# A change to a kernel

A Trainium2 kernel in Tile. Each change is traced through the code before it is run; then its result is given, and at the end why.

## The inputs

From the reference program:

~~~python
D_MODEL = 1024
BATCH = 1
SEQ = 512
DEPTH = 1
CHUNK = 64
N_LEFT_CHUNKS = 8
BAND = (N_LEFT_CHUNKS + 1) * CHUNK
ATT_HEADS = 8
ATT_HEAD_DIM = 64
D_ATT = ATT_HEADS * ATT_HEAD_DIM
D_CONV = D_MODEL // 2
CONV_WIDTH = 3
MAX_REL = 128
N_REL = 2 * MAX_REL + 1
EPS = 1e-6
NEG_BIG = -1e30
IN_SIZES = (D_ATT, D_ATT, D_ATT, D_ATT, D_CONV, D_CONV, D_CONV, D_CONV, D_MODEL, D_MODEL)
IN_COLS = sum(IN_SIZES)
IN_SPLITS = tuple(int(s) for s in np.cumsum(IN_SIZES)[:-1])
DEPTH_2 = 2
HEAD_DIM = 128
N_HEADS_A = 4
A_WIDTH = N_HEADS_A * HEAD_DIM
IDX_HEADS = 8
IDX_DIM = 64
IDX_TOPK_MAX = 256
N_HEADS_B = 4
GLA_DK = 64
GLA_DV = 128
GLA_GATE_RANK = 16
GLA_TAU = 16.0
B_WIDTH = N_HEADS_B * GLA_DV
N_HEADS_C = 8
C_WIDTH = N_HEADS_C * HEAD_DIM
SB_QBLOCK = 128
ROPE_THETA = 500000.0
ROPE_FRACTION = 4
D_FF = 4 * D_MODEL
N_EVEN = (DEPTH_2 + 1) // 2
N_ODD = DEPTH_2 // 2
AB_PROJ = sum(AB_SIZES)
_drawn_inputs = setup_inputs
def setup_inputs(seed=0):
    out = dict(first_inputs(seed))
    for name, value in second_inputs(seed + 1).items():
        if name != "x":
            out[name + "_2"] = value
    return out
def setup_inputs(seed=0):
    import zlib
    import numpy as np
    out = dict(_drawn_inputs(seed))
    spreads = {}
    factors = {'rel_bias': 4.642,
     'conv_b': 4.54,
     'gq_a_2': 8.0,
     'gk_a_2': 8.0,
     'b_gate_2': 2.978,
     'g_gla_2': 6.639,
     'gq_c_2': 8.0,
     'gk_c_2': 8.0}
    for name, (base, spread) in spreads.items():
        noise = np.random.default_rng([zlib.crc32(name.encode()), seed]).standard_normal(out[name].shape)
        drawn = base * np.exp(spread * noise) if base else spread * noise
        out[name] = __import__('jax').numpy.asarray(drawn.astype(out[name].dtype))
    for name, factor in factors.items():
        out[name] = (out[name] * factor).astype(out[name].dtype)
    return out
~~~

## The kernel

This version passes the check below. Parts that the changes do not touch are left out, as marked.

~~~python
from contextlib import ExitStack
import numpy as np
import concourse.bass as bass
import concourse.tile as tile
from concourse import mybir
from concourse.masks import make_identity
F32 = mybir.dt.float32
F32R = mybir.dt.float32r
U8 = mybir.dt.uint8
I32 = mybir.dt.int32
AF = mybir.ActivationFunctionType
ALU = mybir.AluOpType
AX = mybir.AxisListType
P = 128
T = 512
NT = T // P
D = 1024
KD = D // P
# ... lines 19 to 31 left out
BANKS = {"mm": 4, "S0": 1, "S1": 1, "pT": 1, "acc": 1}
def body(tc, A, out, dbg=None):
    nc = tc.nc
    ACT, DVE, PE, POOL = nc.scalar, nc.vector, nc.tensor, nc.gpsimd
    with ExitStack() as es:
        fp = es.enter_context(tc.tile_pool(name="fill", bufs=1))
        wp = es.enter_context(tc.tile_pool(name="w", bufs=1))
        sp = es.enter_context(tc.tile_pool(name="slots", bufs=1))
        cp = es.enter_context(tc.tile_pool(name="const", bufs=1))
        tp = es.enter_context(tc.tile_pool(name="tiny", bufs=1))
        pp = es.enter_context(tc.tile_pool(name="ps", bufs=1, space=bass.MemoryType.PSUM))
# ... lines 43 to 48 left out
        def slot(name, dt=F32, tag="s"):
            return sp.tile([P, T], dt, tag=tag, bufs=SLOTS[tag], name=uid(name))
        def psum(name, tag="mm", shape=(P, T)):
            return pp.tile(list(shape), F32, tag=tag, bufs=BANKS[tag], name=uid(name))
        def tiny(name, n=16, tag="t16", bufs=24):
# ... lines 54 to 82 left out
        ps = psum("warm", "acc")
# ... lines 84 to 106 left out
        def split(src, scale=None, tag="s", cols=slice(0, T)):
# ... lines 108 to 120 left out
        def split_w(raw, w, pieces=1):
            kd = raw.shape[1]
            hi = wp.tile([P, kd, w], F32R, tag="whi", bufs=3, name=uid("whi"))
# ... lines 124 to 131 left out
        def load_raw(kd, w, *parts, pieces=1):
            raw = wp.tile([P, kd, w], F32, tag="raw", bufs=2, name=uid("raw"))
            for dst, view in parts:
                v = view.rearrange("(k p) c -> p k c", p=P)
                n = kd // pieces
                for k in range(0, kd, n):
                    nc.sync.dma_start(raw[:, k:k + n, dst:dst + view.shape[1]], v[:, k:k + n, :])
            return raw
        pending = []
        def later(f):
            pending.append(f)
# ... lines 143 to 156 left out
        def weave(gen, every=1, delay=1, name=""):
            lanes.append([gen, every, delay, name])
# ... lines 159 to 169 left out
        def drain(gen):
            for _ in gen:
                pass
# ... lines 173 to 182 left out
        def fm_tile(hi, lo, mt, xs, evac, i):
            kd = len(xs)
            ps = psum("fm")
# ... lines 186 to 195 left out
        def proj_fm(W, r0, c0, ncols, xs, evac):
            kd = len(xs)
            w = 1024 // kd
            for ch in range(0, ncols, 2 * w):
                cw = min(2 * w, ncols - ch)
                raw = load_raw(kd, cw, (0, W[r0:r0 + kd * P, c0 + ch:c0 + ch + cw]))
                for hf in range(0, cw, w):
                    hi, lo = split_w(raw[:, :, hf:hf + w], w)
                    for mt in range(0, w, P):
                        fm_tile(hi, lo, mt, xs, evac, (ch + hf + mt) // P)
                        yield
        def proj_tok(W, r0, c0, xs, evac, tts=range(NT), pieces=1):
            kd = len(xs)
            pss = {tt: psum("tk") for tt in tts}
            for k0 in range(0, kd, 4):
                raw = load_raw(4, 512, (0, W[r0 + k0 * P:r0 + (k0 + 4) * P, c0:c0 + 512]), pieces=pieces)
                for k2 in range(0, 4, 2):
                    hi, lo = split_w(raw[:, k2:k2 + 2, :], 512, 2 if pieces > 1 and k0 + k2 == 0 else 1)
                    for j in range(2):
                        k = k0 + k2 + j
                        for tt in tts:
                            xh = xs[k][0][:, tt * P:(tt + 1) * P]
                            xl = xs[k][1][:, tt * P:(tt + 1) * P]
                            ps = pss[tt]
                            PE.matmul(ps, xh, hi[:, j, :], start=k == 0, stop=False)
                            PE.matmul(ps, xh, lo[:, j, :], start=False, stop=False)
                            last = PE.matmul(ps, xl, hi[:, j, :], start=False, stop=k == kd - 1)
                            tick(last)
                    run_pending(last)
                    if k < kd - 1:
                        yield
            for tt in tts:
                with first():
                    evac(tt, pss[tt])
            yield
        class SumSq:
            def __init__(self):
                self.acc = slot("ssq")
                self.n = 0
            def add(self, x, scale=1.0):
                if self.n == 0:
                    ACT.activation(self.acc, x, AF.Square, scale=scale)
                else:
                    sq = slot("sq", tag="sq")
                    ACT.activation(sq, x, AF.Square, scale=scale)
# ... lines 241 to 248 stand in the diff
        def bcast(c4, name, tag="mm"):
            ps = psum("bc", tag)
            for tt in range(NT):
                PE.transpose(ps[:, tt * P:(tt + 1) * P], c4[:, tt:tt + 1].to_broadcast([P, P]), ident)
            t_ = slot(name)
            ACT.activation(t_, ps, AF.Copy)
            return t_
        def transposed(srcs, tag="pT"):
            ps = psum("tr", tag)
            for j, s_ in srcs:
                PE.transpose(ps[:, j * P:(j + 1) * P], s_, ident)
            return ps
        def blk(t_, j):
            return t_[:, j * P:(j + 1) * P]
        def transpose_blocks(s, kmax, eng):
            ps = transposed([(kb, blk(s, kb)) for kb in range(kmax // P)])
            t_ = slot("pTs", tag="pTs")
            if eng is ACT:
                ACT.activation(t_[:, :kmax], ps[:, :kmax], AF.Copy)
            else:
                DVE.tensor_copy(t_[:, :kmax], ps[:, :kmax])
            return t_
        r0 = cp.tile([P, NT], F32, name="r0")
        sq0 = slot("sq0", tag="att")
        xu, xn, xf = [None] * KD, [None] * KD, [None] * KD
        def load_step(k):
            ps = transposed([(tt, blk(xblk[k], tt)) for tt in range(NT)], ("S0", "S1", "pT", "acc")[k % 4])
            t_ = "x" if k < 4 else "o"
            hi, lo = slot("hi", F32R, t_), slot("lo", F32R, t_)
            act = ACT.activation(hi, ps, AF.Copy, scale=col("norm_g", k))
            DVE.scalar_tensor_tensor(lo, ps, col("norm_g", k), hi.bitcast(F32), op0=ALU.mult, op1=ALU.subtract)
            xu[k] = hi, lo
            xf[k] = slot("xf")
            ACT.activation(xf[k], ps, AF.Copy)
            with tc.issue_after(act.ins):
                if k == 0:
# ... lines 285 to 290 left out
        def norm_steps():
            for k in range(2, KD):
                load_x(k)
            for k in range(2, KD):
                with first():
                    load_step(k)
                yield
# ... lines 298 to 300 left out
            yield 16
            r0b = box["r0b"] = bcast(r0, "r0b", "acc")
            for k in range(KD):
                DVE.tensor_tensor(xf[k], xf[k], r0b, op=ALU.mult)
                xn[k] = split(xf[k], col("norm_g", k))
                yield 2
        W = A["w_in"]
        box = {}
        vtok = [None] * NT
        def ev_v(tt, ps):
            vtok[tt] = slot("vtok")
            box["v"] = ACT.activation(vtok[tt], ps, AF.Copy, scale=r0[:, tt:tt + 1])
# ... lines 313 to 315 left out
        def ev_q(i, ps):
            q = slot("q", tag="sq")
            DVE.scalar_tensor_tensor(q, ps, 0.125, box["r0b"], op0=ALU.mult, op1=ALU.mult)
# ... lines 319 to 329 left out
        weave(norm_steps(), 3, 2)
        gen = proj_tok(W, 0, 1024, xu, ev_v, pieces=4)
        with tc.issue_after(act[0].ins):
            next(gen)
        drain(gen)
        drain(proj_fm(W, 0, 0, 512, xu, ev_q))
        finish_lanes()
        drain(proj_fm(W, 0, 512, 512, xn, ev_k))
        with tc.issue_after(box["v"].ins):
# ... lines 339 to 353 left out
            NRB = rb.shape[1]
# ... lines 355 to 367 left out
        def band_attention():
            units = [(tt, h) for tt in range(NT) for h in range(8)]
            st, pts, pa, sums = {}, {}, {}, {}
            for i in range(len(units) + 3):
                if i < len(units):
# ... lines 373 to 376 left out
                    ps = psum("S", f"S{h % 2}")
                    scores(ps[:, :kmax], [blk(q_, tt) for q_ in qT[h // 2]], [k_[:, :kmax] for k_ in kz[h]])
                    near = min(kmax, 256)
                    s = st[i] = slot("S", tag="Ss")
# ... lines 381 to 393 left out
                if 0 <= i - 2 < len(units):
                    pts[i - 2] = transpose_blocks(st.pop(i - 2), (units[i - 2][0] + 1) * P, ACT if i % 2 else DVE)
                if 0 <= i - 3:
                    tt, h = units[i - 3]
                    pT = pts.pop(i - 3)
                    if h == 0:
                        pa[tt] = psum("pa", "acc")
                    for kb in range(tt + 1):
                        PE.matmul(pa[tt][:, h * 64:(h + 1) * 64], blk(pT, kb), vtok[kb][:, h * 64:(h + 1) * 64],
# ... lines 403 to 410 left out
                yield
        weave(band_attention(), 3, 2)
# ... lines 413 to 416 left out
        def ev_u(i, ps):
            cu = tp.tile([P, T + 2], F32, tag="R", bufs=2, name=uid("cu"))
# ... lines 419 to 422 left out
            DVE.scalar_tensor_tensor(a, cu[:, 1:T + 1], col("conv_w", 4 + i), a, op0=ALU.mult, op1=ALU.add)
            DVE.scalar_tensor_tensor(a, cu[:, 0:T], col("conv_w", i), a, op0=ALU.mult, op1=ALU.add)
# ... lines 425 to 427 left out
        drain(proj_fm(W, 0, 2560, 512, xn, ev_gc))
        drain(proj_fm(W, 0, 3072, 512, xn, ev_u))
        drain(proj_fm(W, 0, 2048, 512, xn, ev_gb))
# ... lines 431 to 440 left out
        def ev_za(i, ps):
# ... lines 442 to 446 left out
            later(f)
        drain(proj_fm(W, 0, 3584, 512, xn, ev_zc))
        finish_lanes()
        dump("att", att)
        drain(proj_fm(W, 0, 1536, 512, xn, ev_za))
        mx = [None] * KD
        xT = [None] * KD
        for c in range(4):
            ga, gv = {}, {}
            def ev_ga(i, ps, ga=ga, tag="go"):
                ga[i] = slot("ga", tag=tag)
                ACT.activation(ga[i], ps, AF.Sigmoid)
            def ev_ya(i, ps, ga=ga):
                DVE.tensor_tensor(ga[i], ps, ga[i], op=ALU.mult)
            def ev_yc(i, ps, ga=ga, gv=gv, c=c):
                DVE.tensor_tensor(gv[i], ps, gv[i], op=ALU.mult)
                DVE.tensor_tensor(ga[i], ga[i], gv[i], op=ALU.add)
                mx[2 * c + i] = split(ga[i])
            drain(proj_fm(W, 0, 4096 + 256 * c, 256, xn, ev_ga))
            drain(proj_fm(W, 0, 5120 + 256 * c, 256, xn, lambda i, ps, gv=gv: ev_ga(i, ps, gv, "isc")))
            drain(proj_fm(A["w_att_out"], 0, 256 * c, 256, atx, ev_ya))
            drain(proj_fm(A["w_conv_out"], 0, 256 * c, 256, cvx, ev_yc))
        def load_xT(k):
            xr = slot("xr", tag="g")
            nc.scalar.dma_start(xr.rearrange("p (t d) -> p t d", t=NT),
                                xin[:, k * P:(k + 1) * P].rearrange("(t p) d -> p t d", p=P))
            def f():
                ps = transposed([(tt, blk(xr, tt)) for tt in range(NT)])
                xT[k] = slot("xT", tag="x")
                ACT.activation(xT[k], ps, AF.Copy)
            later(f)
        load_xT(0)
        load_xT(1)
        s1, s2 = SumSq(), SumSq()
        x1, nx = [None] * KD, [None] * KD
        R1 = cp.tile([P, NT], F32, name="R1")
# ... lines 483 to 489 stand in the diff
            DVE.tensor_tensor(q2, q2, p2, op=ALU.mult)
            R2 = tiny("R2", NT)
# ... lines 492 to 499 stand in the diff
                dump("x2", x2)
            later(f)
        def ev_x1(i, ps):
            DVE.tensor_tensor(xT[i], ps, xT[i], op=ALU.add)
            x1[i] = xT[i]
            nx[i] = split(x1[i], gg[:, i:i + 1])
            s1.add(x1[i])
            s2.add(x1[i], col("gf", i))
            if i + 2 < KD:
                load_xT(i + 2)
            if i == KD - 1:
                later(block1_scales)
        drain(proj_fm(A["w_out"], 0, 0, 1024, mx, ev_x1))
        W = A["w_in_ab"]
        ISQ = float(P) ** -0.5
        def rope(v, nh, tab, tt, half):
            vv = heads(v, nh)[:, :, 0:2 * half].rearrange("p h (a b) -> p h a b", a=2)
            cs = tab[:, tt, 0, :].rearrange("p (a b) -> p a b", a=2)[:, None, :, :].to_broadcast([P, nh, 2, half])
            sn = tab[:, tt, 1, :].rearrange("p (a b) -> p a b", a=2)[:, None, :, :].to_broadcast([P, nh, 2, half])
            t1 = tp.tile([P, nh, 2, half], F32, tag="rope", bufs=4, name=uid("rp"))
            t2 = tp.tile([P, nh, 2, half], F32, tag="rope", bufs=4, name=uid("rp"))
            POOL.tensor_tensor(t1, vv, cs, op=ALU.mult)
            POOL.tensor_tensor(t2, vv[:, :, ::-1, :], sn, op=ALU.mult)
            POOL.tensor_tensor(vv, t1, t2, op=ALU.add)
        def to_fm(tiles, tts, res, name, scale=1.0, tag="s", parts=False, banks=("pT",)):
            lo, hi = min(tts) * P, (max(tts) + 1) * P
            for i in range(4):
                ps = transposed([(tt, blk(tiles[tt], i)) for tt in tts], banks[i % len(banks)])
                if parts:
                    res[i] = split(ps, tag=tag, cols=slice(lo, hi))
                else:
                    res[i] = slot(name, tag=tag)
                    ACT.activation(res[i][:, lo:hi], ps[:, lo:hi], AF.Copy, scale=scale)
                yield
        iq, iqT = {}, [None] * 4
        def ev_iq(tt, ps):
            iq[tt] = slot("iq", tag="go")
# ... lines 537 to 544 stand in the diff
        sm = slot("sm", tag="isc")
        smv = heads(sm)
        wab = cp.tile([P, NT, 8], F32, name="wab")
        wsg = cp.tile([P, NT, 8], F32, name="wsg")
        ik2 = slot("ik2", tag="isc")
        ikT = []
        def small1():
            ps = transposed([(tt, blk(smf, tt)) for tt in range(NT)])
            ACT.activation(sm, ps, AF.Copy)
            DVE.tensor_scalar(wsg, smv[:, :, 64:72], 0.0, 2.0, op0=ALU.is_ge, op1=ALU.mult)
            DVE.tensor_scalar(wsg, wsg, 1.0, None, op0=ALU.subtract)
            DVE.scalar_tensor_tensor(wab, smv[:, :, 64:72], 0.125 * 8.0 ** -0.5, wsg, op0=ALU.mult, op1=ALU.mult)
            d = heads(ik2)
            POOL.tensor_copy(d[:, :, 0:64], smv[:, :, 0:64])
            rot = d[:, :, 0:16].rearrange("p t (a b) -> p t a b", a=2)
            cs, sn = (ropeI[:, :, j, :].rearrange("p t (a b) -> p t a b", a=2) for j in range(2))
            t1, t2 = (tp.tile([P, NT, 2, 8], F32, tag="rope", bufs=4, name=uid("rp")) for _ in range(2))
            POOL.tensor_tensor(t1, rot, cs, op=ALU.mult)
# ... lines 563 to 569 stand in the diff
                r = slice(64 * j, 64 * j + 64)
                pad_rows(hi.bitcast(F32), j)
                pad_rows(lo.bitcast(F32), j)
                ACT.activation(hi[r, :], ps[r, :], AF.Copy)
                DVE.tensor_tensor(lo[r, :], ps[r, :], hi[r, :].bitcast(F32), op=ALU.subtract)
                ikT.append((hi, lo))
        Bc = []
        def gates():
            abs_, mns = [], []
            for hp in range(2):
                pg = psum("pg", f"S{1 - hp}")
                PE.matmul(pg, blk(wgu, hp), smf, start=True, stop=True)
                ab = slot("ab", tag="g")
                ACT.activation(ab, pg, AF.Abs, bias=col("b_gate", hp))
                mn = slot("mn", tag="g")
                DVE.tensor_scalar(mn, pg, col("b_gate", hp), 0.0, op0=ALU.add, op1=ALU.min)
                abs_.append(ab)
                mns.append(mn)
            yield
            for ab in abs_:
                ACT.activation(ab, ab, AF.Exp, scale=-1.0)
            yield
            for ab, mn in zip(abs_, mns):
                ACT.activation(ab, ab, AF.Ln, bias=1.0)
                POOL.tensor_tensor(mn, mn, ab, op=ALU.subtract)
            yield
            for mn in mns:
                b = slot("Bc")
                for tt in range(NT):
# ... lines 599 to 608 stand in the diff
            DVE.scalar_tensor_tensor(qb[i], ps, 0.125, box["t0b"], op0=ALU.mult, op1=ALU.mult)
# ... lines 610 to 617 stand in the diff
        negm = [n0]
        SIDE = ("S0", "S1", "acc")
        def index_scores():
            n = 0
            for tt in (1, 2, 3):
                kmax = (tt + 1) * P
                acc = slot("isc", tag="isc")
                negm.append(acc)
                for h in range(8):
                    ps = psum("is", SIDE[n % 3])
                    n += 1
                    scores(ps[:, :kmax], [blk(q_, tt) for q_ in iqT[h // 2]], [k_[:, :kmax] for k_ in ikT[h % 2]])
                    rl = slot("rl", tag="Ss")
                    ACT.activation(rl[:, :kmax], ps[:, :kmax], AF.Relu, scale=wab[:, tt, h:h + 1])
                    if h == 0:
                        DVE.tensor_scalar(acc[:, :kmax], rl[:, :kmax], wsg[:, tt, h:h + 1], None, op0=ALU.mult)
                    else:
                        DVE.scalar_tensor_tensor(acc[:, :kmax], rl[:, :kmax], wsg[:, tt, h:h + 1], acc[:, :kmax],
                                                 op0=ALU.mult, op1=ALU.add)
                    yield
                POOL.memset(acc[0:64, kmax - 64:kmax], -1e38)
                if tt == 1:
                    weave(best_keys(), 2, 2, "keys")
        def best_keys():
            for tt in (1, 2, 3):
                kmax = (tt + 1) * P
                while len(negm) <= tt + (tt < 3):
                    yield
                acc = negm[tt]
                for r_ in range(16):
                    m8 = tp.tile([P, 8], F32, tag="m8", bufs=4, name=uid("m8"))
                    DVE.max(out=m8, in_=acc[:, :kmax])
# ... lines 650 to 655 stand in the diff
                res[tt] = slot(name, tag=tag)
                ACT.activation(res[tt], ps, AF.Copy, scale=scale[:, tt:tt + 1])
            return res, ev
        def gained(gofs, name):
            t_ = cp.tile([P, NT, 2, 32], F32, name=name)
            g_ = gab[:, gofs:gofs + 32]
            POOL.tensor_tensor(t_[:, :, 0, :], ropeA[:, :, 0, :], g_[:, None, :].to_broadcast([P, NT, 32]), op=ALU.mult)
            for j in range(2):
                POOL.tensor_tensor(t_[:, :, 1, 16 * j:16 * j + 16], ropeA[:, :, 1, 16 * j:16 * j + 16],
                                   g_[:, None, 16 - 16 * j:32 - 16 * j].to_broadcast([P, NT, 16]), op=ALU.mult)
            return t_
        def qk_side(c0, tab, gcol, post, name, banks):
            raw_, res = [None] * NT, [None] * NT
            ssq = cp.tile([P, NT, 4], F32, name=name + "_ss")
            def ev(tt, ps):
                raw_[tt] = slot(name, tag="go")
                ACT.activation(raw_[tt], ps, AF.Copy, scale=T0[:, tt:tt + 1])
                sq = slot("sq", tag="sq")
                if name == "ka":
                    for h in range(4):
                        ACT.activation(blk(sq, h), blk(raw_[tt], h), AF.Square, accum_out=ssq[:, tt, h:h + 1])
                else:
                    ACT.activation(sq, raw_[tt], AF.Square)
                    DVE.reduce_sum(ssq[:, tt, :], heads(sq), axis=AX.X)
                rope(raw_[tt], 4, tab, tt, 16)
                if tt < NT - 1:
                    return
                rs_ = cp.tile([P, NT * 4], F32, name=name + "_rs")
                mean_rsqrt(rs_, ssq.rearrange("p t h -> p (t h)"), NT * 4, P)
                if post != 1.0:
                    DVE.tensor_scalar(rs_, rs_, post, None, op0=ALU.mult)
                for h in range(4):
# ... lines 688 to 694 stand in the diff
        hsel = cp.tile([P, 2], F32, name="hsel")
        POOL.memset(hsel, 0.0)
        POOL.memset(hsel[0:64, 0:1], 1.0)
        POOL.memset(hsel[64:128, 1:2], 1.0)
        ngr = [0]
        def gram_bank():
            ngr[0] += 1
            return psum("gr", SIDE[ngr[0] % 2], (P, NT, P))
        def diagonal(hp):
            own = slot("own", tag="g")
            POOL.tensor_tensor(own, kb_[hp], qb[hp], op=ALU.mult)
            yield
            ps = gram_bank()
            for b in range(NT):
                PE.matmul(ps[:, b, 0:2], blk(own, b), hsel, start=True, stop=True)
            dsb = tp.tile([P, NT, 2], F32, tag="dsb", bufs=2, name=uid("dsb"))
            DVE.tensor_copy(dsb, ps[:, :, 0:2])
            for j in range(2):
                for b in range(NT):
                    ACT.activation(gatt[2 * hp + j][:, b, :], ident, AF.Copy, scale=dsb[:, b, j:j + 1])
            yield
        def level(hp, li, m, yz):
            def v4(t_):
                return t_.rearrange("p (g a m) -> p g a m", a=2, m=m)
            def upper(ap):
                return ap.rearrange("p b (g a m) -> p b g a m", a=2, m=m)[:, :, :, 1, :]
            bv = v4(Bc[hp])
            dl = slot("dl", tag="g")
            dv = v4(dl)
            ref = bv[:, :, 0, m - 1:m]
            POOL.tensor_tensor(dv, bv, ref[:, :, :, None].to_broadcast([P, T // (2 * m), 2, m]), op=ALU.subtract)
            ACT.activation(dv[:, :, 1, :], dv[:, :, 1, :], AF.Exp, scale=1.0 / 16)
            ACT.activation(dv[:, :, 0, :], dv[:, :, 0, :], AF.Exp, scale=-1.0 / 16)
            POOL.tensor_tensor(dv[:, :, 0, :], dv[:, :, 0, :], v4(kb_[hp])[:, :, 0, :], op=ALU.mult)
            for j in range(2):
                r = slice(j * 64, (j + 1) * 64)
                (DVE if j else POOL).tensor_tensor(yz[r, :, j, :].rearrange("p b (g m) -> p b g m", m=m), upper(heads(dl)[r]),
                                   upper(heads(qb[hp])[r]), op=ALU.mult)
            yield
# ... lines 734 to 746 left out
        def grams():
# ... lines 748 to 755 left out
            for hp in range(2):
                yield from diagonal(hp)
            for i, lv in enumerate(todo):
                drain(lv)
                if i + 2 < len(todo):
                    next(todo[i + 2])
                yield
        qes, kes, states = [], [], [[None] * NT for _ in range(2)]
        ets = []
        def decayed():
            for hp in range(2):
# ... lines 767 to 780 left out
                yield 8
# ... lines 782 to 785 left out
                yield
        def sum_states():
            for hp in range(2):
                sts = [slot("st") for _ in range(2)]
                for t_ in sts:
                    POOL.memset(t_, 0.0)
                for b in range(NT - 1):
                    ps = psum("kv", ("pT", "acc")[b % 2], (P, 2 * P))
                    PE.matmul(ps, blk(kes[hp], b), vb[b][:, 2 * hp * P:(2 * hp + 2) * P], start=True, stop=True)
                    new = states[hp][b + 1] = sts[b // 2][:, (b % 2) * 2 * P:(b % 2 + 1) * 2 * P]
                    for j in range(2):
                        r, c_ = slice(64 * j, 64 * j + 64), slice(P * j, P * j + P)
                        if b == 0:
                            DVE.tensor_copy(new[r, c_], ps[r, c_])
                        else:
                            DVE.scalar_tensor_tensor(new[r, c_], states[hp][b][r, c_], ets[hp][r, b, :], ps[r, c_],
                                                     op0=ALU.mult, op1=ALU.add)
                    yield
        oax = []
        def attend():
            units = [(h, tt) for h in range(4) for tt in range(NT)]
            st, pts, po = {}, {}, {}
            for i in range(len(units) + 3):
                if i < len(units):
                    h, tt = units[i]
                    kmax = (tt + 1) * P
                    ps = psum("S", f"S{i % 2}")
                    PE.matmul(ps[:, :kmax], blk(qaT[h], tt), kaT[h][:, :kmax], start=True, stop=True)
                    s = st[i] = slot("S", tag="Ss")
# ... lines 815 to 824 left out
                if 0 <= i - 2 < len(units):
                    pts[i - 2] = transpose_blocks(st.pop(i - 2), (units[i - 2][1] + 1) * P, ACT)
                if 0 <= i - 3:
                    h, tt = units[i - 3]
                    pT = pts.pop(i - 3)
                    if tt == 0:
                        po[h] = psum("oa", "acc")
                    for kb in range(tt + 1):
                        PE.matmul(blk(po[h], tt), blk(va[kb], h), blk(pT, kb), start=kb == 0, stop=kb == tt)
                    if tt == NT - 1:
                        oax.append(split(po[h], tag="o"))
                yield 1 if i % 3 == 0 else 2
        obx = []
        def decay_out():
            pos, ob = [], []
            so, ro = tiny("so", 16), tiny("ro", 16)
            for tt in range(NT):
                po = psum("ob", ("S0", "S1", "acc", "pT")[tt])
                pos.append(po)
                for hp in range(2):
                    if tt:
                        PE.matmul(po[:, 2 * hp * P:(2 * hp + 2) * P], blk(qes[hp], tt), states[hp][tt], start=True,
                                  stop=False)
                    for h in (2 * hp, 2 * hp + 1):
                        PE.matmul(blk(po, h), gatt[h][:, tt, :], blk(vb[tt], h), start=tt == 0,
                                  stop=tt == 0 or h % 2 == 1)
                sq = slot("sq", tag="sq")
                ACT.activation(sq, po, AF.Square)
                DVE.reduce_sum(so[:, tt * 4:(tt + 1) * 4], heads(sq), axis=AX.X)
                yield
            mean_rsqrt(ro, so, 16, P)
            for tt in (3, 0, 1, 2):
                o_ = slot("ob")
                for h in range(4):
                    DVE.scalar_tensor_tensor(blk(o_, h), blk(pos[tt], h), ro[:, tt * 4 + h:tt * 4 + h + 1],
                                             blk(gs[tt], h), op0=ALU.mult, op1=ALU.mult)
                ob.append(o_)
            ob = ob[1:] + ob[:1]
            dump("ob", ob)
            yield 16
            for i in range(4):
                obx.append(split(transposed([(tt, blk(ob[tt], i)) for tt in range(NT)], ("pT", "acc")[i % 2]), col("ggla", 0)))
                yield 2
        gs = [None] * NT
        def ev_og(tt, ps):
            a = slot("og", tag="g")
            ACT.activation(a, ps, AF.Copy, scale=T0[:, tt:tt + 1])
            g_ = slot("ogs")
# ... lines 873 to 886 stand in the diff
        va, ev = tok_copy(T0, "va")
        drain(proj_tok(W, 0, 1024, nx, ev))
        finish_lanes("keys")
        finish_lanes("qk")
        finish_lanes("out")
        weave(attend(), 1, 1)
        def residual(x, ss, gname, nxt, done):
            def ev(i, ps):
                DVE.tensor_tensor(x[i], ps, x[i], op=ALU.add)
                nxt[i] = split(x[i], col(gname, i))
                ss.add(x[i])
                if i == KD - 1:
                    later(done)
            return ev
        def add_to(x):
            def ev(i, ps):
                DVE.tensor_tensor(x[i], ps, x[i], op=ALU.add)
            return ev
        def scale_of(ss, dst, after=None):
            def f():
                mean_rsqrt(dst, ss.total(), NT, D)
                if after is not None:
                    later(after)
            return f
        x = x2
        nx3 = [None] * KD
        T3 = cp.tile([P, NT], F32, name="T3")
        def mk_bcast(c4, name):
            def f():
                box[name] = bcast(c4, name)
            return f
        drain(proj_fm(A["w_out_ab"], 512, 0, 1024, obx, add_to(x)))
        finish_lanes()
        dump("oa", [x_[0].bitcast(F32) for x_ in oax])
        ss3 = SumSq()
        drain(proj_fm(A["w_out_ab"], 0, 0, 1024, oax, residual(x, ss3, "gn0", nx3, scale_of(ss3, T3, mk_bcast(T3, "t3b")))))
        dump("x3", x)
        H = T // 2
        def half(t_, j):
            return t_[:, j * H:(j + 1) * H]
        def relu_sq(ps, rbc, tag):
            a = slot("ha", tag=tag)
            DVE.scalar_tensor_tensor(a, ps, 0.0, box[rbc], op0=ALU.max, op1=ALU.mult)
            ACT.activation(a, a, AF.Square)
            return a
        def ready(rbc, f):
            if rbc in box:
                f()
            else:
                later(f)
        def forms(q, b1, b2, res):
# ... lines 938 to 942 left out
            if q % 2 == 0:
                res["B11"] = slot("hi", F32R), slot("lo", F32R)
            h_, l_ = (half(t_, q % 2) for t_ in res["B11"])
# ... lines 946 to 953 left out
            res[q] = out
        def weight_forms(raw):
            r = raw.rearrange("p (j a) (b c) -> p j a b c", a=2, b=2)
            a11, a12, a21, a22 = (r[:, :, a, b, :] for b in range(2) for a in range(2))
            res = {}
# ... lines 959 to 963 left out
            with first():
                hi = wp.tile([P, 8, P], F32R, tag="whi", bufs=3, name=uid("whi"))
                lo = wp.tile([P, 8, P], F32R, tag="wlo", bufs=3, name=uid("wlo"))
                put(raw[:, :, 0:P], hi, lo)
                for a, n_ in enumerate(("A11", "A12")):
                    res[n_] = [(hi[:, 2 * j + a, :], lo[:, 2 * j + a, :]) for j in range(4)]
                S = {n_: tile4(slot("ws", tag="Ss")) for n_ in ("S1", "S2", "S4", "S3")}
                hi2 = wp.tile([P, 2, 4, P], F32R, tag="whi", bufs=3, name=uid("whi"))
                lo2 = wp.tile([P, 2, 4, P], F32R, tag="wlo", bufs=3, name=uid("wlo"))
                DVE.tensor_tensor(S["S1"], a21, a22, op=ALU.add)
                DVE.tensor_tensor(S["S2"], S["S1"], a11, op=ALU.add)
                for i, n_ in enumerate(("S1", "S2")):
                    put(S[n_], hi2[:, i], lo2[:, i])
                    res[n_] = [(hi2[:, i, j, :], lo2[:, i, j, :]) for j in range(4)]
                DVE.tensor_tensor(S["S4"], S["S2"], a12, op=ALU.add)
                DVE.tensor_tensor(S["S3"], a11, a21, op=ALU.add)
                for n_, src in (("A22", a22), ("S4", S["S4"]), ("S3", S["S3"])):
                    h_, l_ = tile4(slot("wh", F32R, "isc")), tile4(slot("wl", F32R, "att"))
                    put(src, h_, l_)
                    res[n_] = [(h_[:, j, :], l_[:, j, :]) for j in range(4)]
            return res
        def down_pair(Wd, g, mp, F, x, E):
            raw = load_raw(KD, 2 * P, (0, Wd[g * 1024:(g + 1) * 1024, mp * 2 * P:(mp + 1) * 2 * P]))
            w = weight_forms(raw)
            banks = [psum("sw") for _ in range(4)]
            plan = (("A11", "B11"), ("S1", "T1"), ("S2", "T2"), ("A22", "T4"), ("A12", "B21"), ("S4", "B22"), ("S3", "T3"))
            xa, xb = x[2 * mp], x[2 * mp + 1]
            for n, (wf, xf) in enumerate(plan):
                ps = banks[n // 2]
# ... lines 993 to 1022 left out
        def mlp(Wu, Wd, nxs, rbc, x):
# ... lines 1024 to 1037 left out
            for g in range(4):
                e_ = ev(g)
                if g == 0:
                    drain(proj_fm(Wu, 0, 0, 1024, nxs, e_))
                else:
# ... lines 1043 to 1047 left out
                    drain(proj_fm(Wu, 0, g * 1024 + 256, 768, nxs, lambda i, ps: e_(i + 2, ps)))
                if g < 3:
                    nxt = ev(g + 1)
                    drain(proj_fm(Wu, 0, (g + 1) * 1024, 256, nxs, nxt))
# ... lines 1052 to 1059 left out
        drain(proj_fm(A["w_down0"], 3072, 0, 1024, hid, residual(x, ss4, "gm1", nx4, lambda: (
            scale_of(ss4, T4)(), DVE.tensor_tensor(t4sq, T4, T4, op=ALU.mult)))))
        dump("x4", x)
        W = A["w_in_c"]
# ... lines 1064 to 1071 left out
        def c_side(grp, c0, is_q):
            nm_ = "cq" if is_q else "ck"
            raw_, res = [None] * NT, [None] * 4
            ssq = cp.tile([P, NT, 4], F32, name=uid(nm_ + "ss"))
            rr = []
            def ev(tt, ps):
                raw_[tt] = slot(nm_, tag="go")
                ACT.activation(raw_[tt], ps, AF.Copy)
                sq = slot("sq", tag="sq")
                ACT.activation(sq, raw_[tt], AF.Square)
# ... lines 1082 to 1085 left out
                if not is_q:
                    for t2 in range(NT):
                        POOL.tensor_tensor(heads(raw_[t2]), heads(raw_[t2]),
                                           rr[0][:, t2, :, None].to_broadcast([P, 4, P]), op=ALU.mult)
                weave(to_fm(raw_, range(NT), res, nm_ + "T", 1.0 if is_q else gqk), 2, 20)
            drain(proj_tok(W, 0, c0, nx4, ev))
            return res, rr
        def stick_breaking(cq, ck, vcv, rq):
# ... lines 1094 to 1096 left out
            st, ats, po = {}, {}, {}
            for i in range(len(units) + 3):
                if i < len(units):
                    h, tt = units[i]
                    kmax = (tt + 1) * P
                    ps = psum("S", f"S{i % 2}")
                    PE.matmul(ps[:, :kmax], blk(cq[h], tt), ck[h][:, :kmax], start=True, stop=True)
                    sg = st[i] = slot("sgp", tag="Ss")
# ... lines 1105 to 1112 left out
                    R = tp.tile([P, T + 2], F32, tag="R", bufs=2, name=uid("R"))
# ... lines 1114 to 1117 left out
                if 0 <= i - 2 < len(units):
                    ats[i - 2] = transpose_blocks(st.pop(i - 2), (units[i - 2][1] + 1) * P, ACT if i % 2 else DVE)
                if 0 <= i - 3:
                    h, tt = units[i - 3]
                    aT = ats.pop(i - 3)
                    if tt == 0:
                        po[h] = psum("oc", "acc")
# ... lines 1125 to 1128 left out
                yield (3 if i < 3 else None)
        def c_group(grp):
# ... lines 1131 to 1133 left out
            gen = proj_tok(W, 0, 2048 + 512 * grp, nx4, ev)
# ... lines 1135 to 1137 left out
            weave(stick_breaking(cq, ck, vcv, rq[0]), 5 if grp == 0 else 2, 1)
            drain(gen)
# ... lines 1140 to 1143 left out
        drain(proj_fm(A["w_out_c"], 0, 0, 1024, ocx[:4], add_to(x)))
        drain(proj_fm(A["w_out_c"], 512, 0, 1024, ocx[4:6], add_to(x)))
        finish_lanes()
        ss5 = SumSq()
        drain(proj_fm(A["w_out_c"], 768, 0, 1024, ocx[6:],
# ... lines 1149 to 1160 left out
        for hf in range(2):
# ... lines 1162 to 1164 left out
            drain(proj_tok(A["w_down1"], 3072, hf * 512, hid, ev_o))
def host_arrays(inp):
    a = {n: np.ascontiguousarray(np.asarray(v)) for n, v in inp.items()}
    A = {"x": a["x"][0], "w_in": a["w_in"][0], "w_att_out": a["w_att_out"][0], "w_conv_out": a["w_conv_out"][0],
# ... lines 1169 to 1171 left out
    def c(v):
        return np.asarray(v).reshape(-1, P).T
    parts = [c(a["norm_g"][0]), c(a["final_norm_g"]), c(a["g_mix_2"][0]), c(a["g_mix_2"][1]), c(a["g_ffn_2"][0]),
             c(a["g_ffn_2"][1]), c(a["conv_w"][0]), c(a["conv_b"][0]), c(a["b_gate_2"][0]), c(a["gq_c_2"][0]),
             c(a["gk_c_2"][0]), np.broadcast_to(a["rel_bias"][0][:, 256][None, :], (P, 8))]
    for n_ in ("gq_a_2", "gk_a_2"):
        parts.append(np.concatenate([np.ones(32, np.float32), a[n_][0][32:]])[:, None])
    parts.append(a["g_gla_2"][0][:, None])
    A["vec"] = np.concatenate(parts, axis=1)
# ... lines 1181 to 1184 left out
    pos = np.arange(T, dtype=np.float32)
# ... lines 1186 to 1200 left out
def kernel(**inputs):
# ... lines 1202 to 1205 left out
    A = {n: nc.dram_tensor(f"in_{n}", a.shape, mybir.dt.from_np(a.dtype), kind="ExternalInput").ap()
         for n, a in arrays.items()}
    out = nc.dram_tensor("out_0", (T, D), F32, kind="ExternalOutput").ap()
# ... lines 1209 to 1211 left out
    return r.results[0]["out_0"].reshape(1, T, D)
~~~

## The check

Each version is built for the chip and then run in the instruction-level simulator with its race detector on. The run must end, and the outputs must be finite and agree with the reference within bounds. A version can fail by a data race, a semaphore race, a deadlock, NaN or inf, wrong values, a read of memory that it has not written, or a refusal by the build. The simulator fills memory that was never written with NaN and refuses most reads of bytes that still belong to an earlier tile. Tile gives a tile its slot at its first write; tiles of one tag take their slots in the order in which the code first writes them, while other ready work may be reordered; a deadlock over slots is found when the kernel is built. The race detector takes semaphore waits and drains, with what follows from them, as order. Queue order serves between TensorE's matmuls and transposes, except in the row-tile case below; on another engine it does not order a compute instruction's write after an earlier compute instruction's read, whatever the distance. It also counts as data races, when nothing orders them, two engines on one PSUM bank and 32-partition quadrant, reads included; two matmuls from different row tiles of one tiling mode into one bank and quadrant; and two Pool instructions in which different Q7 cores both read or both write the same 16 partitions, the cores being counted from each operand's start partition. A wait on an engine's compute instruction covers its earlier compute instructions. Most reads of SBUF or PSUM bytes last written under another tensor's name are refused, padding included.

## Change 1, to the kernel above

~~~diff
--- before.py
+++ after.py
@@ -241,8 +241,8 @@
                     eng = DVE if self.n >= KD - 2 else POOL
                     eng.tensor_tensor(self.acc, self.acc, sq, op=ALU.add)
                 self.n += 1
-            def total(self):
-                ps = psum("st", shape=(P, NT))
+            def total(self, tag="mm"):
+                ps = psum("st", tag, (P, NT))
                 for tt in range(NT):
                     PE.matmul(ps[:, tt:tt + 1], self.acc[:, tt * P:(tt + 1) * P], ones, start=True, stop=True)
                 return ps
@@ -483,7 +483,7 @@
         T0 = cp.tile([P, NT], F32, name="T0")
         x2 = [None] * KD
         def block1_scales():
-            p1, p2 = s1.total(), s2.total()
+            p1, p2 = s1.total("S0"), s2.total("S1")
             mean_rsqrt(R1, p1, NT, D)
             q2 = tiny("q2", NT)
             DVE.tensor_tensor(q2, R1, R1, op=ALU.mult)
@@ -492,8 +492,8 @@
             mean_rsqrt(R2, q2, NT, D)
             DVE.tensor_tensor(T0, R1, R2, op=ALU.mult)
             def f():
-                box["t0b"] = bcast(T0, "t0b")
-                r1b = bcast(R1, "r1b")
+                box["t0b"] = bcast(T0, "t0b", "acc")
+                r1b = bcast(R1, "r1b", "pT")
                 for k in range(KD):
                     DVE.scalar_tensor_tensor(x1[k], x1[k], col("gf", k), r1b, op0=ALU.mult, op1=ALU.mult)
                     x2[k] = x1[k]
@@ -537,8 +537,7 @@
             ACT.activation(iq[tt], ps, AF.Copy, scale=T0[:, tt:tt + 1])
             rope(iq[tt], 8, ropeI, tt, 8)
             if tt == NT - 1:
-                weave(to_fm(iq, (1, 2, 3), iqT, "iqT", tag="o", parts=True), 4, 18)
-        drain(proj_tok(W, 0, 1536, nx, ev_iq, tts=(1, 2, 3)))
+                weave(to_fm(iq, (1, 2, 3), iqT, "iqT", tag="o", parts=True), 4, 14)
         raw = load_raw(KD, P, (0, W[:, 2048:2176]), (96, W[:, 3144:3160]))
         shi, slo = split_w(raw, P)
         smf = slot("smf", tag="isc")
@@ -563,7 +562,7 @@
             POOL.tensor_tensor(t2, rot[:, :, ::-1, :], sn, op=ALU.mult)
             POOL.tensor_tensor(rot, t1, t2, op=ALU.add)
             POOL.tensor_copy(d[:, :, 64:128], d[:, :, 0:64])
-            yield 17
+            yield 14
             ps = transposed([(tt, blk(ik2, tt)) for tt in range(NT)])
             for j in range(2):
                 hi, lo = slot("hi", F32R), slot("lo", F32R)
@@ -599,10 +598,14 @@
                     DVE.tensor_tensor_scan(blk(b, tt), ones.to_broadcast([P, P]), blk(mn, tt), 0.0, op0=ALU.mult, op1=ALU.add)
                 Bc.append(b)
         def ev_small(i, ps):
+            if "t0b" not in box:
+                later(lambda: ev_small(i, ps))
+                return
             DVE.tensor_tensor(smf, ps, box["t0b"], op=ALU.mult)
             weave(small1(), 1, 4)
             weave(gates(), 4, 7)
         fm_tile(shi, slo, 0, nx, ev_small, 0)
+        drain(proj_tok(W, 0, 1536, nx, ev_iq, tts=(1, 2, 3)))
         qb, kb_ = [None] * 2, [None] * 2
         def ev_qb(i, ps):
             qb[i] = slot("qb")
@@ -610,8 +613,6 @@
         def ev_kb(i, ps):
             kb_[i] = slot("kb")
             DVE.tensor_tensor(kb_[i], ps, box["t0b"], op=ALU.mult)
-        drain(proj_fm(W, 0, 2120, 256, nx, ev_qb))
-        drain(proj_fm(W, 0, 2376, 256, nx, ev_kb))
         n0 = fp.tile([P, P], F32, name="negm0")
         POOL.memset(n0, 0.0)
         POOL.memset(n0[0:64, 64:128], NEG)
@@ -650,6 +651,9 @@
                     DVE.match_replace(out=acc[:, :kmax], in_to_replace=m8, in_values=acc[:, :kmax], imm_value=-3e38)
                     yield 2 + r_ % 2
                 DVE.tensor_scalar(acc[:, :kmax], acc[:, :kmax], -2e38, NEG, op0=ALU.is_gt, op1=ALU.mult)
+        weave(index_scores(), 1, 31)
+        drain(proj_fm(W, 0, 2120, 256, nx, ev_qb))
+        drain(proj_fm(W, 0, 2376, 256, nx, ev_kb))
         def tok_copy(scale, name, tag="s"):
             res = [None] * NT
             def ev(tt, ps):
@@ -688,7 +692,7 @@
                     for t2 in range(NT):
                         v = blk(raw_[t2], h)
                         ACT.activation(v, v, AF.Copy, scale=rs_[:, t2 * 4 + h:t2 * 4 + h + 1])
-                weave(to_fm(raw_, range(NT), res, name + "T", gcol, banks=banks), 2, 24, "qk")
+                weave(to_fm(raw_, range(NT), res, name + "T", gcol, banks=banks), 2, 24 if name == "qa" else 30, "qk")
             drain(proj_tok(W, 0, c0, nx, ev))
             return res
         gatt = [heads(slot("gatt", tag="att")) for _ in range(4)]
@@ -873,14 +877,13 @@
             ACT.activation(g_, a, AF.Sigmoid)
             POOL.tensor_tensor(g_, g_, a, op=ALU.mult)
             gs[tt] = g_
-        weave(index_scores(), 1, 9)
         vb, ev = tok_copy(T0, "vb")
         weave(grams(), 5, 36, "grams")
         weave(decayed(), 1, 40, "grams")
         drain(proj_tok(W, 0, 2632, nx, ev))
         drain(proj_tok(W, 0, 3160, nx, ev_og))
         kaT = qk_side(512, gained(P, "ropeK"), col("gkr"), 1.0, "ka", ("pT", "acc"))
-        weave(sum_states(), 4, 2, "grams")
+        weave(sum_states(), 4, 14, "grams")
         qaT = qk_side(0, gained(0, "ropeQ"), col("gqr"), ISQ, "qa", ("S0", "S1"))
         finish_lanes("grams")
         weave(decay_out(), 1, 1, "out")
~~~

### Trace

1. Hunks in order.
 - `SumSq.total` gains `tag`; the shape is still (P, NT).
 - `block1_scales`: the two totals move from `mm` to `S0` and `S1`; the broadcasts move to `acc` and `pT`.
 - `to_fm(iq…)` delay 18 becomes 14; the `iq` projection moves below the small `fm_tile`.
 - `small1`: `yield 17` becomes `yield 14`.
 - `ev_small` defers itself while `t0b` is not in `box`; it keeps its `mm` bank meanwhile.
 - The `qb`/`kb` projections move below `best_keys`; `weave(index_scores(), 1, 31)` now precedes them.
 - `qk_side`: the `to_fm` delay stays 24 for `qa` and becomes 30 for `ka`.
 - `sum_states` delay 2 becomes 14; the old `index_scores` weave is removed.

2. `total(tag)`: the call `psum("st", tag, (P, NT))` matches `psum(name, tag, shape)`. The other caller, `ss.total()`, keeps `mm`. Each column is one start/stop matmul into disjoint columns of one bank, and nothing is accumulated over two matmuls, so the clearing of written-bits is harmless.

3. `block1_scales`: are two PSUM inputs given to one VectorE instruction? `q2` is SBUF and `p2` is PSUM, so there is one. The banks `S0`, `S1`, `acc` and `pT` belong to lanes closed by `finish_lanes()` earlier, apart from short uses such as `load_xT`'s of `pT`, which its ACT copy ends. Closed.

4. Can `ev_small` meet a missing `t0b`? `block1_scales` is queued at `i == KD - 1` and queues `f`, which writes `box["t0b"]`. The printed guard `if "t0b" not in box:` puts a retry behind those entries. The body of `run_pending` is left out; with FIFO order, the retry follows `f`. While it waits, the small tile has one `mm` bank and `proj_tok` with `tts=(1, 2, 3)` has three: 1 + 3 = 4 = `BANKS["mm"]`. The chain to `t0b` uses no `mm` bank, so it does not need the projection to end. `T0` is written before `ev_iq` is traced, since that comes after all 8 k.

5. Is `index_scores` traced before `iqT` and `ikT` exist? One `tick` is made per (k, tt) in `proj_tok`. The printed `weave` takes an interval, then a delay. `to_fm(iq)` is woven at the end of the `iq` projection: steps at ticks 14, 18, 22, 26. `index_scores` is woven at the same point and starts at 31. `small1` is woven within the 24 ticks of the `iq` projection or just before, and its second part comes 4 + 14 = 18 ticks later, also before 31. The names `best_keys`, `negm`, `wab` are bound above the weave. That order holds.

6. `isc` slots: `smf`, `sm`, `ik2`, then three `acc`. The last reads of the first three are in `small1` and in the first step of `gates` (delay 7), all traced before tick 31. The number of `isc` slots is left out, but the sequence is the former one. No fault found there.

7. `ka` delay 30. `ev` for `ka` weaves `to_fm(raw_, …, banks=("pT", "acc"))` with interval 2 at the end of the `ka` projection. The next ticks are those of the `qa` projection: 8 k × 4 tts = 32. Steps of `to_fm`: i=0 at 30 (`pT`), i=1 at 32 (`acc`), i=2 at 34 (`pT`), i=3 at 36 (`acc`). Formerly they were at 24, 26, 28, 30, all within the 32 ticks. Now i=2 and i=3 fall at ticks 2 and 4 of the projection after `qa`, unless `finish_lanes("grams")` also steps other lanes; its body is left out, though it takes a lane name and `finish_lanes("qk")` is called separately later.

8. What shares those ticks? After `finish_lanes("grams")`, `decay_out` is woven with `1, 1` as "out" (the line stands among the omitted ones, apart from the printed `weave(decay_out(), 1, 1, "out")`). Its steps take `("S0", "S1", "acc", "pT")[tt]`: tick 1 `S0`, tick 2 `S1`, tick 3 `acc`, tick 4 `pT`. All four are kept in `pos` and read last in the tick-5 step, by `DVE.scalar_tensor_tensor(blk(o_, h), blk(pos[tt], h), …)`.

9. So `ka` i=3 is traced at tick 4, asking for `acc`, which has one bank and which `pos[2]` took at tick 3. It cannot write until the `o_` for tt=2 has been written. Is that only a delay? `to_fm` writes `res[i] = slot(name, tag=tag)` with tag `"s"`, and `o_ = slot("ob")` is also tag `"s"`. Tiles of one tag get their first write in code order, so `res[3]` (tick 4) must precede every `o_` (tick 5). `res[3]` waits for its transposes, those for `acc`, `acc` for the `o_` reads of `pos[2]`, and `o_` for `res[3]`. That is a closed cycle, independent of how many `s` slots there are.

10. Sensitivity: with the first `to_fm` step one tick later, i=3 is at tick 5. The "qk" lane was appended before "out", so it is still traced before the `o_` step if lanes run in list order, and the cycle remains. One tick earlier, i=3 would reach `acc` before `pos[2]` and this cycle would vanish.

11. A second strain: `qa`'s `raw_` tiles use tag `go`, as `ka`'s do. Every `ka` tile is read by i=2 and i=3, now traced after `qa`'s evacuations. With fewer than 8 `go` slots, those evacuations keep `mm` banks until the late transposes run. If `tick(last)` puts the lane's PE work behind the next projection's matmul, which itself needs an `mm` bank, a second cycle appears. The `SLOTS` table and `tick` are left out, so this stays possible rather than shown.

12. `sum_states` at 14 with interval 4: its six steps reach tick 34, and `finish_lanes("grams")` closes the rest before `decay_out`. `kes`, `vb` and `ets` are earlier. No fault.

13. Weighing: the data moves and the `ev_small` guard hold by the printed lines. The 30-tick delay pushes the last `ka` transposes into the span where `decay_out` keeps `acc`, and the order within tag `s` turns that wait into a cycle found when the kernel is built. The remaining doubt lies in the unseen lane counter and `finish_lanes`. A deadlock is forecast.

Verdict before the run: it deadlocks (chance of passing: 27 in 100).

### Result

The version deadlocked.

~~~text
DeadlockException: Deadlock detected!
Tile R_1977_9811 (needed by I-9812, InstMemset from kernel.py::1117) is waiting for a slot of tag 'R' of pool 'tiny' (bufs=2); all of that tag's slots are held by R_1969_9765, R_1973_9788.
Tile tr_1073_5177 (needed by I-5178, InstMatmult from kernel.py::259) is waiting for a slot of tag 'acc' of pool 'ps' (bufs=1); all of that tag's slots are held by ob_1071_5164.
Tile tr_1095_5317 (needed by I-5318, InstMatmult from kernel.py::259) is waiting for a slot of tag 'S0' of pool 'ps' (bufs=1); all of that tag's slots are held by ob_1065_5133.
Tile tr_1102_5343 (needed by I-5344, InstMatmult from kernel.py::259) is waiting for a slot of tag 'S1' of pool 'ps' (bufs=1); all of that tag's slots are held by ob_1069_5151.
Tile raw_1294_5965 (needed by I-5966, InstDMACopy from kernel.py::138) is waiting for a slot of tag 'raw' of pool 'w' (bufs=2); all of that tag's slots are held by raw_1204_5652, raw_1274_5873.
Tile whi_1254_5795 (needed by I-5797, InstActivation from kernel.py::129) is waiting for a slot of tag 'whi' of pool 'w' (bufs=3); all of that tag's slots are held by whi_1116_5402, whi_1157_5513, whi_1205_5654.
If the tiles on a line above must be live at the same time, raise bufs= for their tag or give some of them another tag.
  line 1212, in kernel: with tile.TileContext(nc) as tc:
~~~

## Trying a fix

Step 9 found it. `tr_1073_5177` is the fourth `ka` transpose, asking for `acc`, and `ob_1071_5164` is `pos[2]`, which keeps that bank. The S0 and S1 lines show the other unread `pos` banks. The repair must trace that transpose before tick 3; 28 does so.

~~~diff
--- before.py
+++ after.py
@@ -693,5 +693,5 @@
                         v = blk(raw_[t2], h)
                         ACT.activation(v, v, AF.Copy, scale=rs_[:, t2 * 4 + h:t2 * 4 + h + 1])
-                weave(to_fm(raw_, range(NT), res, name + "T", gcol, banks=banks), 2, 24 if name == "qa" else 30, "qk")
+                weave(to_fm(raw_, range(NT), res, name + "T", gcol, banks=banks), 2, 24 if name == "qa" else 28, "qk")
             drain(proj_tok(W, 0, c0, nx, ev))
             return res
~~~

The `ka` steps fall at 28, 30, 32 and 34, so the last `acc` transpose is traced at tick 2 after `qa`, before `pos[2]` at tick 3, and `res[3]` no longer waits for an `o_`. One more `s` tile now precedes the last step of `sum_states`, which could crowd that tag. No `go` wait is listed in the message, which argues against step 11. A second hidden cycle or race remains possible. Chance of passing: 76 in 100.

The patched version passed the check.

The pass confirms that delay 28 cures the fault for the check; the patched version was not run on a chip. It gives up two ticks of the longer delay and keeps the rest. "The repair must trace that transpose before tick 3" is too strong: another bank order for `ka` could also keep that transpose off `acc`, and at tick 3 itself the "qk" lane, which the names show is traced before "out", would still come before `pos[2]`. The S0 and S1 lines show two of the other three `pos` banks; `pos[3]` in `pT` has no line in the message. The tick counts rest partly on the left-out body of `tick`. The `s` count was not tested alone.

## Why change 1 failed

The rule that decides is the check's stated one: tiles of one tag are first written in code order, so a tile traced earlier can hold back a later one even where slots are free. The message prints no line for `s`; that link comes from the printed `res[i] = slot(name, tag=tag)` and `o_ = slot("ob")`. Before the change, delay 24 put the steps at 24, 26, 28 and 30, before `decay_out` took any bank.

On a chip. The build stops while the instructions are being ordered, so no program exists and nothing reaches a chip.

The trace in hindsight. Steps 7 to 9 decided it, and the order of the names bears out their count. Step 8 is false in "the line stands among the omitted ones": `weave(decay_out(), 1, 1, "out")` is printed as context at the end of the first diff. Steps 4, 6, 7, 10 and 11 leaned on left-out lines (`run_pending`, `SLOTS`, `finish_lanes`, lane order, `tick`). The result settles step 7's doubt about `finish_lanes("grams")`. Step 11's second strain is not in the message, which lists no wait on `go` or `mm`. The patched version still traces the last `ka` step, which reads all four `ka` tiles, after `qa`'s evacuations, and it passes. Step 12 stands: the patched version keeps delay 14 for `sum_states`.

To carry over. When a woven generator's delay is changed, add delay and steps against the ticks of the projection it runs under; if a step spills over, check which later generator holds its one-bank PSUM tag, and whether that holder's release needs a later tile of a tag the spilled step writes first.
